# Router top-k for the sample sequence split into two half-sequence searches, with a merge in the expert stage

A Trainium2 kernel in raw Bass, reviewed for correctness before it was run.

## The reference

~~~python
import jax, jax.numpy as jnp
from jax import lax
import numpy as np
D_MODEL = 1024
BATCH = 1
SEQ = 256
DEPTH = 1
DEC_BATCH = 1
DEC_SEQ = 1024
PAST_LEN = 128
D_A = 1024
A_CHUNK = 128
A_GROUPS = 8
A_GROUP_DIM = D_A // A_GROUPS
D_B = 1024
B_HEAD_DIM = 128
B_HEADS = D_B // B_HEAD_DIM
B_CHUNK = 16
N_EXPERTS = 16
EXPERT_FF = 1024
CAPACITY_FACTOR = 2
EPS = 1e-6
SPLIT_SIZES = (D_A, D_A, D_B, D_B, D_B, D_B, D_B, D_MODEL, D_MODEL)
D_IN = 2 * D_A + 5 * D_B + 2 * D_MODEL
kernel_name = "hybrid_gmlp_hgrn2_ec_encoder"
def rmsnorm(x, g):
    xf = x.astype(jnp.float32)
    y = xf * lax.rsqrt(jnp.mean(xf * xf, axis=-1, keepdims=True) + EPS)
    return (y * g.astype(jnp.float32)).astype(x.dtype)
def split_cols(z):
    out = []
    start = 0
    for s in SPLIT_SIZES:
        out.append(z[..., start:start + s])
        start += s
    return out
def lower_bounds(lb_logits):
    p = jax.nn.softmax(lb_logits.astype(jnp.float32), axis=1)
    c = jnp.cumsum(p, axis=1)
    return c - c[:, :1]
def gmlp_branch(u, v, vnorm_g, w_s, b_s):
    Bn, L, _ = v.shape
    n = L // A_CHUNK
    v = rmsnorm(v, vnorm_g)
    vc = v.reshape(Bn, n, A_CHUNK, A_GROUPS, A_GROUP_DIM)
    s = jnp.einsum('gts,bnsgc->bntgc', w_s, vc) + b_s.T[None, None, :, :, None]
    return u * s.reshape(Bn, L, D_A)
def chunk_gla(q, k, v, g):
    Bn, H, L, K = q.shape
    V = v.shape[-1]
    n = L // B_CHUNK
    def to_chunks(t):
        return t.reshape(Bn, H, n, B_CHUNK, t.shape[-1]).transpose(2, 0, 1, 3, 4)
    tri = jnp.tril(jnp.ones((B_CHUNK, B_CHUNK), dtype=bool))[:, :, None]
    def step(S, inp):
        qt, kt, vt, gt = inp
        G = jnp.cumsum(gt, axis=2)
        G_last = G[:, :, -1:, :]
        o_inter = jnp.einsum('bhtk,bhkv->bhtv', qt * jnp.exp(G), S)
        D = G[:, :, :, None, :] - G[:, :, None, :, :]
        decay = jnp.exp(jnp.where(tri, D, -jnp.inf))
        A = jnp.einsum('bhtk,bhtsk->bhts', qt, decay * kt[:, :, None, :, :])
        o = o_inter + jnp.einsum('bhts,bhsv->bhtv', A, vt)
        S = jnp.exp(G_last[:, :, 0, :])[..., None] * S + jnp.einsum(
            'bhsk,bhsv->bhkv', kt * jnp.exp(G_last - G), vt)
        return S, o
    S0 = jnp.zeros((Bn, H, K, V), jnp.float32)
    _, o = lax.scan(step, S0, (to_chunks(q), to_chunks(k), to_chunks(v), to_chunks(g)))
    return o.transpose(1, 2, 0, 3, 4).reshape(Bn, H, L, V)
def hgrn2_branch(q, i, z_fwd, z_bwd, lb, onorm_g, g_out):
    Bn, L, _ = q.shape
    def heads(t):
        return t.astype(jnp.float32).reshape(Bn, L, B_HEADS, B_HEAD_DIM).transpose(0, 2, 1, 3)
    def gates(z, lb_dir):
        lbh = lb_dir.reshape(1, B_HEADS, 1, B_HEAD_DIM)
        zh = heads(z)
        log_f = jnp.logaddexp(jnp.log(lbh), jnp.log1p(-lbh) + jax.nn.log_sigmoid(zh))
        k = (1.0 - lbh) * jax.nn.sigmoid(-zh)
        return k, log_f
    def rev(t):
        return jnp.flip(t, axis=2)
    qh, vh = heads(q), heads(i)
    k_f, g_f = gates(z_fwd, lb[0])
    k_b, g_b = gates(z_bwd, lb[1])
    o = chunk_gla(jnp.concatenate([qh, rev(qh)], axis=1),
                  jnp.concatenate([k_f, rev(k_b)], axis=1),
                  jnp.concatenate([vh, rev(vh)], axis=1),
                  jnp.concatenate([g_f, rev(g_b)], axis=1))
    o = o[:, :B_HEADS] + rev(o[:, B_HEADS:])
    o = o * lax.rsqrt(jnp.mean(o * o, axis=-1, keepdims=True) + EPS) * onorm_g.astype(jnp.float32)
    o = o.transpose(0, 2, 1, 3).reshape(Bn, L, D_B).astype(g_out.dtype)
    return o * jax.nn.silu(g_out)
def expert_choice_ffn(x, w_r, w_g, w_u, w_d):
    Bn, L, D = x.shape
    T = Bn * L
    C = CAPACITY_FACTOR * T // N_EXPERTS
    xt = x.reshape(T, D)
    aff = jax.nn.softmax(jnp.einsum('td,de->te', xt, w_r).astype(jnp.float32), axis=-1)
    gate, idx = lax.top_k(aff.T, C)
    xe = xt[idx]
    h = jax.nn.silu(jnp.einsum('ecd,edf->ecf', xe, w_g)) * jnp.einsum('ecd,edf->ecf', xe, w_u)
    ye = jnp.einsum('ecf,efd->ecd', h, w_d) * gate[..., None].astype(x.dtype)
    y = jnp.zeros_like(xt).at[idx.reshape(-1)].add(ye.reshape(-1, D))
    return y.reshape(Bn, L, D)
def trunk(x, norm1_g, w_in, a_vnorm_g, a_spatial_w, a_spatial_b, b_lb_logits, b_onorm_g,
          w_branch_a, w_branch_b, w_out, norm2_g, w_router, w_exp_gate, w_exp_up,
          w_exp_down, final_g):
    lbs = lower_bounds(b_lb_logits)
    for l in range(DEPTH):
        h = rmsnorm(x, norm1_g[l])
        z = jnp.einsum('bld,de->ble', h, w_in[l])
        u, v, q, i, z_f, z_b, g_o, g_a, g_b = split_cols(z)
        ya = gmlp_branch(jax.nn.gelu(u), jax.nn.gelu(v), a_vnorm_g[l], a_spatial_w[l], a_spatial_b[l])
        yb = hgrn2_branch(q, i, z_f, z_b, lbs[:, l], b_onorm_g[l], g_o)
        m = (jax.nn.sigmoid(g_a) * jnp.einsum('bla,ad->bld', ya, w_branch_a[l])
             + jax.nn.sigmoid(g_b) * jnp.einsum('blc,cd->bld', yb, w_branch_b[l]))
        x = x + jnp.einsum('bld,de->ble', m, w_out[l])
        x = x + expert_choice_ffn(rmsnorm(x, norm2_g[l]), w_router[l], w_exp_gate[l],
                                  w_exp_up[l], w_exp_down[l])
    return rmsnorm(x, final_g)
def setup_inputs(seed: int = 0) -> dict:
    key = jax.random.key(seed)
    ks = jax.random.split(key, 20)
    f32 = jnp.float32
    def nrm(k, shape, scale):
        return jax.random.normal(k, shape, f32) * scale
    return {
        'x_prompt': nrm(ks[0], (BATCH, SEQ, D_MODEL), 1.0),
        'x_sample': nrm(ks[1], (DEC_BATCH, DEC_SEQ, D_MODEL), 1.0),
        'norm1_g': 1.0 + nrm(ks[2], (DEPTH, D_MODEL), 0.02),
        'w_in': nrm(ks[3], (DEPTH, D_MODEL, D_IN), D_MODEL ** -0.5),
        'a_vnorm_g': 1.0 + nrm(ks[4], (DEPTH, D_A), 0.02),
        'a_spatial_w': nrm(ks[5], (DEPTH, A_GROUPS, A_CHUNK, A_CHUNK), A_CHUNK ** -0.5),
        'a_spatial_b': 1.0 + nrm(ks[6], (DEPTH, A_GROUPS, A_CHUNK), 0.02),
        'b_lb_logits': 1.0 + nrm(ks[7], (2, DEPTH, D_B), 0.1),
        'b_onorm_g': 1.0 + nrm(ks[8], (DEPTH, B_HEAD_DIM), 0.02),
        'w_branch_a': nrm(ks[9], (DEPTH, D_A, D_MODEL), D_A ** -0.5),
        'w_branch_b': nrm(ks[10], (DEPTH, D_B, D_MODEL), D_B ** -0.5),
        'w_out': nrm(ks[11], (DEPTH, D_MODEL, D_MODEL), D_MODEL ** -0.5),
        'norm2_g': 1.0 + nrm(ks[12], (DEPTH, D_MODEL), 0.02),
        'w_router': nrm(ks[13], (DEPTH, D_MODEL, N_EXPERTS), D_MODEL ** -0.5),
        'w_exp_gate': nrm(ks[14], (DEPTH, N_EXPERTS, D_MODEL, EXPERT_FF), D_MODEL ** -0.5),
        'w_exp_up': nrm(ks[15], (DEPTH, N_EXPERTS, D_MODEL, EXPERT_FF), D_MODEL ** -0.5),
        'w_exp_down': nrm(ks[16], (DEPTH, N_EXPERTS, EXPERT_FF, D_MODEL), EXPERT_FF ** -0.5),
        'final_g': 1.0 + nrm(ks[17], (D_MODEL,), 0.02),
    }
def reference(x_prompt, x_sample, norm1_g, w_in, a_vnorm_g, a_spatial_w, a_spatial_b,
              b_lb_logits, b_onorm_g, w_branch_a, w_branch_b, w_out, norm2_g, w_router,
              w_exp_gate, w_exp_up, w_exp_down, final_g):
    y_prompt = trunk(x_prompt, norm1_g, w_in, a_vnorm_g, a_spatial_w, a_spatial_b, b_lb_logits,
                     b_onorm_g, w_branch_a, w_branch_b, w_out, norm2_g, w_router, w_exp_gate,
                     w_exp_up, w_exp_down, final_g)
    y_sample = trunk(x_sample, norm1_g, w_in, a_vnorm_g, a_spatial_w, a_spatial_b, b_lb_logits,
                     b_onorm_g, w_branch_a, w_branch_b, w_out, norm2_g, w_router, w_exp_gate,
                     w_exp_up, w_exp_down, final_g)
    return (y_prompt, y_sample)
_drawn_inputs = setup_inputs
def setup_inputs(seed=0):
    import zlib
    import numpy as np
    out = dict(_drawn_inputs(seed))
    spreads = {}
    factors = {'a_vnorm_g': 5.754,
     'a_spatial_b': 5.931,
     'b_onorm_g': 4.906,
     'norm2_g': 3.549,
     'final_g': 2.871}
    for name, (base, spread) in spreads.items():
        noise = np.random.default_rng([zlib.crc32(name.encode()), seed]).standard_normal(out[name].shape)
        drawn = base * np.exp(spread * noise) if base else spread * noise
        out[name] = __import__('jax').numpy.asarray(drawn.astype(out[name].dtype))
    for name, factor in factors.items():
        out[name] = (out[name] * factor).astype(out[name].dtype)
    return out
~~~

## The kernel before

This version passed the check below.

Parts that the change does not touch are left out, as marked.

~~~python
from contextlib import ExitStack
import concourse.bass as bass
from concourse import mybir
F32 = mybir.dt.float32
F32R = mybir.dt.float32r
U32 = mybir.dt.uint32
I32 = mybir.dt.int32
U8 = mybir.dt.uint8
ALU = mybir.AluOpType
ACT = mybir.ActivationFunctionType
AX = mybir.AxisListType
P = 128
D = 1024
KC = D // P
T_PROMPT = 256
T_SAMPLE = 1024
T = T_PROMPT + T_SAMPLE
NT = T // P
NT_PROMPT = T_PROMPT // P
GROUPS = D // P
HEADS = D // P
NE = 16
CAP_S = 2 * T_SAMPLE // NE
CAP_P = 2 * T_PROMPT // NE
SLOTS = CAP_S + CAP_P
EPS = 1e-6
PART = 320
PARTS = T // PART
LEVELS = 7
CREDIT = 8
COL_U, COL_V, COL_Q, COL_I, COL_ZF, COL_ZB, COL_GO, COL_GA, COL_GB = (j * D for j in range(9))
SEQS = ((0, NT_PROMPT), (NT_PROMPT, NT))
def cols(w, c0):
    return w.rearrange("(k p) n -> p k n", p=P)[:, :, bass.ds(c0, P)]
class Stage:
    def __init__(self, nc, name):
        self.nc, self.name, self.ctx, self.sems = nc, name, ExitStack(), []
        self.waited = None
# ... lines 39 to 41 left out
    def __exit__(self, *a):
        if self.sems and a[0] is None:
            for sem in self.sems:
                self.nc.gpsimd.sem_clear(sem)
                self.nc.release_semaphore(sem)
        return self.ctx.__exit__(*a)
    def sb(self, name, shape, dt=F32):
        return self.ctx.enter_context(self.nc.sbuf_tensor(f"{self.name}_{name}", shape, dt))
    def ps(self, name, shape, dt=F32):
        return self.ctx.enter_context(self.nc.psum_tensor(f"{self.name}_{name}", shape, dt))
    def sem(self, name):
        self.sems.append(self.nc.alloc_semaphore(f"{self.name}_{name}"))
# ... lines 54 to 62 left out
class WeightStream:
# ... lines 64 to 83 left out
    def back(self, slots, t):
        return next(d for d in range(1, self.per + 1) if slots[(t - d) % self.per] == slots[t])
    def load(self, sp, r, t, src):
        n = self.per * r + t - self.back(self.raw_slot, t)
        sp.wait_ge(self.hi_ready, n + 1 + CREDIT)
        sp.wait_ge(self.lo_ready, n + 1 + CREDIT)
        self.st.stand(sp)
        sp.dma_start(self.raw[self.raw_slot[t]][:], src).then_inc(self.loaded[self.raw_slot[t]], 16)
    def split_hi(self, nc, act, r, t):
        rs, s = self.raw_slot[t], self.slot[t]
# ... lines 94 to 103 left out
    def multiply(self, nc, pe, r, t, part, x_hi, x_lo, rows=None):
# ... lines 105 to 110 left out
        for k in range(KC):
# ... lines 112 to 115 left out
            mm = nc.tensor.matmul(out, self.lo[s][:, k, :], x_hi[:, k, c], start=False, stop=(k == KC - 1))
        mm.then_inc(self.group_done, 1)
    def result(self, eng, r, t, part):
        g = PARTS * t + part
# ... lines 120 to 135 left out
def norm_in(nc, C, x_prompt, x_sample, norm1_g, h_hi, h_lo, next_tile):
    PAIRS = NT // 2
    with Stage(nc, "n1") as st:
# ... lines 139 to 149 left out
        with st.block() as block:
            @block.sync
            def _(sp):
                sp.dma_start(x[:, 0:2, :], x_prompt.rearrange("b (t p) d -> p (b t) d", p=P)).then_inc(x_loaded[0], 16)
                sp.dma_start(gain[:], norm1_g.broadcast_to([P, D])).then_inc(gain_loaded, 16)
                xs = x_sample.rearrange("b (t p) d -> p (b t) d", p=P)
                for j in range(1, PAIRS):
# ... lines 157 to 186 left out
            def _(dve):
                def scale(t):
                    dve.wait_ge(ssq_ready, t + 1)
                    nc.vector.tensor_scalar(var[:, t:t + 1], ssq[:, t:t + 1], 1.0 / D, EPS, ALU.mult,
                                            ALU.add).then_inc(var_ready, 1)
                    dve.wait_ge(std_ready, t + 1)
                    nc.vector.reciprocal(rstd[:, t:t + 1], std[:, t:t + 1]).then_inc(rstd_ready, 1)
# ... lines 194 to 196 left out
                    nc.vector.scalar_tensor_tensor(out=xn[:, t % 2, :], in0=x[:, t, :], scalar=rstd[:, t:t + 1],
                                                   in1=gain[:], op0=ALU.mult, op1=ALU.mult).then_inc(xn_ready, 1)
                dve.wait_ge(gain_loaded, 16)
                scale(0)
# ... lines 201 to 208 left out
            def _(pe):
                for t in range(NT):
# ... lines 211 to 213 left out
                    for k in range(KC):
                        mm = nc.tensor.transpose(xT[:, t % 2, k, :], xn[:, t % 2, k * P:(k + 1) * P], C.ident[:])
                    mm.then_inc(xT_ready, 1)
def constants(nc, C, st, b_lb_logits, b_onorm_g, a_vnorm_g):
    C.ident = st.sb("ident", [P, P])
# ... lines 219 to 225 left out
    with Stage(nc, "const") as s:
# ... lines 227 to 233 left out
        with s.block() as block:
# ... lines 235 to 241 left out
            def _(pool):
# ... lines 243 to 246 left out
                for l in range(LEVELS):
# ... lines 248 to 250 left out
                    nc.gpsimd.affine_select(out=blocks, in_=ones, compare_op=ALU.is_ge, fill=0.0, base=0,
                                            pattern=[[-b, P // b], [0, b]], channel_multiplier=1).then_inc(half, 1)
                pool.wait_ge(half, LEVELS)
                for l in range(LEVELS):
# ... lines 255 to 290 left out
def hgrn2(nc, C, w_in, h_hi, h_lo, yb_dram, next_tile):
    order = (COL_I, COL_Q, COL_ZF, COL_ZB, COL_GO)
    TI, TQ, TZF, TZB, TGO = range(5)
    with Stage(nc, "hg") as st:
        W = WeightStream(st, len(order), C.first_tile)
        q, vT, v, so, A, Kt_f, Kt_b = (st.sb(n, [P, T]) for n in ("q", "vT", "v", "so", "A", "Kt_f", "Kt_b"))
        f_f, f_b, tot_f, tot_b = (st.sb(n, [P, T]) for n in ("f_f", "f_b", "tot_f", "tot_b"))
        Q = st.sb("Q", [P, 2, T])
# ... lines 299 to 305 left out
        G = st.ps("G", [P, 6, 4, P])
# ... lines 307 to 320 left out
        STEPS = 13
        DIAG, KTF, KTB, STATE, OUT, ONES = 0, 8, 9, 10, 11, 12
        NQ = 2 * (LEVELS + 1)
        NY = 3
# ... lines 325 to 660 left out
def gmlp(nc, C, w_in, w_s, b_s, h_hi, h_lo, ya_dram, next_tile):
    PER, ROUNDS = 2, GROUPS // 2
    with Stage(nc, "gm") as st:
        W = WeightStream(st, PER, C.first_tile)
# ... lines 665 to 674 left out
        G = st.ps("G", [P, 6, 4, P])
# ... lines 676 to 848 left out
class RowSplit:
    def __init__(self, st, src, ring, parts, hi, lo):
        self.src, self.ring, self.hi, self.lo = src, ring, hi, lo
        n = T // parts
# ... lines 853 to 855 left out
    def load(self, sp):
        for i, (k, c) in enumerate(self.pieces):
# ... lines 858 to 861 left out
            b = i % len(self.ring)
            sp.dma_start(self.ring[b], self.src[k * P:(k + 1) * P, c]).then_inc(self.loaded[b], 16)
    def split_hi(self, nc, act, i):
        k, c = self.pieces[i]
# ... lines 866 to 879 left out
def merge(nc, C, name, w_in, col_gate, w_branch, y_dram, m_in, m_out, h_hi, h_lo, next_tile):
    PER = 2
    GATE, BRANCH = 0, 1
    with Stage(nc, name) as st:
        W = WeightStream(st, PER, C.first_tile)
# ... lines 885 to 914 left out
        def dve_round(dve, r):
# ... lines 916 to 919 left out
            for part in range(PARTS):
                c = slice(part * PART, (part + 1) * PART)
                out, free = W.result(dve, r, BRANCH, part)
                nc.vector.tensor_tensor(m[:, c], out, sg[:, c], ALU.mult).then_inc(free, 1)
                if adds:
                    W_done = PARTS // 2 * (PER * r + BRANCH) + part // 2 + 1 + CREDIT
                    dve.wait_ge(W.bank_free[(PARTS * BRANCH + part) % 2], W_done)
                    nc.vector.tensor_tensor(m[:, c], m[:, c], m_prev[:, c], ALU.add).then_inc(s["added"], 1)
        with st.block() as block:
            @block.sync
# ... lines 930 to 970 left out
            def _(pe):
                W.pe_credit(pe)
                def pe_round(r, first):
                    for part in range(PARTS):
                        W.multiply(nc, pe, r, GATE, part, h_hi, h_lo)
# ... lines 976 to 989 left out
def residual(nc, C, x_prompt, x_sample, w_out, m_dram, x2):
    PER, ROUNDS = 2, KC // 2
    with Stage(nc, "wo") as st:
        W = WeightStream(st, PER)
# ... lines 994 to 996 left out
        G = st.ps("G", [P, 6, 4, P])
# ... lines 998 to 1001 left out
        def pe_turn(pe, r, t):
            W.moved(pe, r, t)
            pe.wait_ge(s["added"], PER * r + t - 1 + CREDIT)
            for c in range(NT):
                mm = nc.tensor.transpose(Gc[:, 12 * t + c, :], o[t][:, c * P:(c + 1) * P], C.ident[:])
            mm.then_inc(s["turned"], 1)
        def pe_round(pe, r, first):
            for t in range(PER):
                for part in range(PARTS):
# ... lines 1011 to 1013 left out
        def act_round(act, r, last):
            for t in range(PER):
                if not (last and t == PER - 1):
                    W.split_hi(nc, act, r + t, (t + 1) % PER)
                act.wait_ge(s["turned"], PER * r + t - 1 + CREDIT)
                for part in range(PARTS):
                    out, free = W.result(act, r, t, part)
                    nc.scalar.activation(o[t][:, part * PART:(part + 1) * PART], out, ACT.Copy).then_inc(free, 1)
        with st.block() as block:
            @block.sync
            def _(sp):
                for t in range(PER):
                    W.load(sp, 0, t, cols(w_out, t * P))
                rows.load(sp)
                sp.dma_start(x2[:, 0:NT_PROMPT, :], x_prompt.rearrange("b (t p) d -> p (b t) d", p=P)).then_inc(s["x_loaded"], 16)
                sp.dma_start(x2[:, NT_PROMPT:NT, :], x_sample.rearrange("b (t p) d -> p (b t) d", p=P)).then_inc(s["x_loaded"], 16)
                with sp.Fori(1, ROUNDS) as r:
                    for t in range(PER):
# ... lines 1032 to 1057 left out
                pe_turn(pe, ROUNDS - 1, 1)
            @block.vector
            def _(dve):
                dve.sem_inc(s["added"], CREDIT)
                rows.split_lo(dve, nc.vector, 1, rows.lo_odd)
                dve.wait_ge(s["x_loaded"], 32)
                with dve.Fori(0, ROUNDS) as r:
                    for t in range(PER):
                        n = PER * r + t
                        dve.wait_ge(s["turned"], n + 1 + CREDIT)
                        x = x2[:, :, bass.ds(n * P, P)]
                        nc.vector.tensor_tensor(x, Gc[:, 12 * t:12 * t + NT, :], x, ALU.add).then_inc(s["added"], 1)
def route(nc, C, norm2_g, w_router, x2, x3, h2, aff):
    PAIRS = NT // 2
    with Stage(nc, "rt") as st:
        gain, junk = st.sb("gain", [P, D]), st.sb("junk", [P, D])
        wr = st.sb("wr", [P, KC, NE])
        h = st.sb("h", [P, NT, D])
        hT = st.sb("hT", [P, 2, KC, P])
        ssq, var, std, rstd, top, total, inv = (st.sb(n, [P, NT]) for n in ("ssq", "var", "std", "rstd", "top", "total", "inv"))
        shifted, expo, prob = (st.sb(n, [P, NT, NE]) for n in ("shifted", "expo", "prob"))
        turned = st.ps("turned", [P, 2, KC, P])
        logits_bank = st.ps("logits", [P, 512])
        logits = logits_bank[:, 0:NT * NE].rearrange("p (t e) -> p t e", e=NE)
        affT = st.ps("affT", [P, 3 * 512])
        s = {n: st.sem(n) for n in ("loaded", "x3_stored", "ssq_ready", "var_ready", "std_ready", "rstd_ready",
                                    "h_ready", "h_turned", "hT_ready", "logits_ready", "top_ready", "shifted_ready",
                                    "exp_ready", "total_ready", "inv_ready", "prob_ready", "aff_turned", "h_stored")}
        def wide(x):
            return x[:].unsqueeze(2).broadcast_to([P, NT, NE])
        with st.block() as block:
            @block.sync
            def _(sp):
                sp.dma_start(gain[:], norm2_g.broadcast_to([P, D])).then_inc(s["loaded"], 16)
                sp.dma_start(wr[:], w_router.rearrange("(k p) e -> p k e", p=P)).then_inc(s["loaded"], 16)
                for dst, a, z in ((x3[0], 0, NT_PROMPT), (x3[1], NT_PROMPT, NT)):
                    sp.dma_start(dst.rearrange("(t p) d -> p t d", p=P), x2[:, a:z, :]).then_inc(s["x3_stored"], 16)
                h2_rows = [x.rearrange("(t p) d -> p t d", p=P) for x in h2]
                for j in range(PAIRS):
                    sp.wait_ge(s["h_ready"], 2 * j + 2)
                    dst = h2_rows[0] if j == 0 else h2_rows[1][:, 2 * j - 2:2 * j, :]
                    sp.dma_start(dst, h[:, 2 * j:2 * j + 2, :]).then_inc(s["h_stored"], 16)
                sp.wait_ge(s["x3_stored"], 32)
                sp.wait_ge(s["h_stored"], 16 * PAIRS)
            @block.scalar
            def _(act):
                def square(t):
                    if t:
                        act.wait_ge(s["ssq_ready"], t)
                    nc.scalar.activation(junk[:], x2[:, t, :], ACT.Square, accum_out=ssq[:, t:t + 1]).then_inc(s["ssq_ready"], 1)
                def root(t):
                    act.wait_ge(s["var_ready"], t + 1)
# ... lines 1110 to 1113 left out
                for t in range(NT):
# ... lines 1115 to 1119 left out
                    if t >= 2:
                        act.wait_ge(s["logits_ready"], t - 1)
                    nc.scalar.activation(hT[:, t % 2], turned[:, t % 2], ACT.Copy).then_inc(s["hT_ready"], 1)
                act.wait_ge(s["shifted_ready"], 1)
                nc.scalar.activation(expo[:], shifted[:], ACT.Exp).then_inc(s["exp_ready"], 1)
            @block.tensor
            def _(pe):
                def logit(t):
                    pe.wait_ge(s["hT_ready"], t + 1)
                    for k in range(KC):
                        mm = nc.tensor.matmul(logits[:, t, :], hT[:, t % 2, k, :], wr[:, k, :], start=(k == 0), stop=(k == KC - 1))
                    mm.then_inc(s["logits_ready"], 1)
                for t in range(NT):
                    pe.wait_ge(s["h_ready"], t + 1)
                    if t >= 2:
                        pe.wait_ge(s["hT_ready"], t - 1)
                    for k in range(KC):
                        mm = nc.tensor.transpose(turned[:, t % 2, k, :], h[:, t, k * P:(k + 1) * P], C.ident[:])
                    mm.then_inc(s["h_turned"], 1)
                    if t:
                        logit(t - 1)
                logit(NT - 1)
                pe.wait_ge(s["prob_ready"], 1)
                for t in range(NT):
                    mm = nc.tensor.transpose(affT[0:NE, t * P:(t + 1) * P], prob[:, t, :], C.ident[:])
                mm.then_inc(s["aff_turned"], 1)
            @block.vector
            def _(dve):
                def variance(t):
                    dve.wait_ge(s["ssq_ready"], t + 1)
                    nc.vector.tensor_scalar(var[:, t:t + 1], ssq[:, t:t + 1], 1.0 / D, EPS, ALU.mult, ALU.add).then_inc(s["var_ready"], 1)
                variance(0)
                dve.wait_ge(s["loaded"], 32)
                for t in range(NT):
                    c = slice(t, t + 1)
                    if t + 1 < NT:
                        variance(t + 1)
                    dve.wait_ge(s["std_ready"], t + 1)
                    nc.vector.reciprocal(rstd[:, c], std[:, c]).then_inc(s["rstd_ready"], 1)
                    dve.wait_ge(s["rstd_ready"], t + 1)
                    nc.vector.scalar_tensor_tensor(out=h[:, t, :], in0=x2[:, t, :], scalar=rstd[:, c], in1=gain[:],
                                                   op0=ALU.mult, op1=ALU.mult).then_inc(s["h_ready"], 1)
                dve.wait_ge(s["logits_ready"], NT)
                nc.vector.tensor_reduce(top[:], logits, AX.X, ALU.max).then_inc(s["top_ready"], 1)
                dve.wait_ge(s["top_ready"], 1)
                nc.vector.tensor_tensor(shifted[:], logits, wide(top), ALU.subtract).then_inc(s["shifted_ready"], 1)
                dve.wait_ge(s["exp_ready"], 1)
                nc.vector.tensor_reduce(total[:], expo[:], AX.X, ALU.add).then_inc(s["total_ready"], 1)
                dve.wait_ge(s["total_ready"], 1)
                nc.vector.reciprocal(inv[:], total[:]).then_inc(s["inv_ready"], 1)
                dve.wait_ge(s["inv_ready"], 1)
                nc.vector.tensor_tensor(prob[:], expo[:], wide(inv), ALU.mult).then_inc(s["prob_ready"], 1)
                dve.wait_ge(s["aff_turned"], 1)
                nc.vector.tensor_copy(aff[:], affT[0:NE, 0:T])
def experts(nc, C, aff, h2, x3, w_g, w_u, w_d):
    WAVES_S, WAVES_P = CAP_S // 8, CAP_P // 8
    TILES = 3 * KC
    FIRST_DOWN = 2 * KC
    WIDTH = 2 * P
    PIECES = 3 * D // WIDTH
    RAW = PIECES // 2
    FIRST_DOWN_PIECE = 2 * D // WIDTH
    RING, BANKS = 12, 3
    AHEAD = 10
    DVE_AHEAD = 6
    BANKX = 3
    CR = TILES
    TURN_X = FIRST_DOWN + 2
    ADD, GATHER = 1, 3
    def piece_of(t):
        if t < FIRST_DOWN:
            j, which = t // 2, t % 2
            return 2 * (j // 2) + which, (j % 2) * P
        j = t - FIRST_DOWN
        return FIRST_DOWN_PIECE + j // 2, (j % 2) * P
    def lo_done(e, t):
        return s["w_lo_pool"] if t % 2 else s["w_lo_dve"], TILES // 2 * e + t // 2 + 1
    with Stage(nc, "ex") as st:
        val_s, val_p = st.sb("val_s", [NE, CAP_S]), st.sb("val_p", [NE, CAP_P])
        idx_s, idx_p = st.sb("idx_s", [NE, CAP_S], U32), st.sb("idx_p", [NE, CAP_P], U32)
        idxf_s, idxf_p = st.sb("idxf_s", [NE, CAP_S]), st.sb("idxf_p", [NE, CAP_P])
        gate_s, gate_p = st.sb("gate_s", [P, NE]), st.sb("gate_p", [CAP_P, NE])
        col_s, col_p = st.sb("col_s", [P, NE], U32), st.sb("col_p", [CAP_P, NE], U32)
        cur_s, cur_p = st.sb("cur_s", [P, 1], U32), st.sb("cur_p", [CAP_P, 1], U32)
        out_s, out_p = st.sb("out_s", [P, 1], U32), st.sb("out_p", [CAP_P, 1], U32)
        raw = [st.sb(f"raw{p}", [P, KC, WIDTH]) for p in range(RAW)]
        w_hi = [st.sb(f"w_hi{i}", [P, KC, P], F32R) for i in range(RING)]
        w_lo = [st.sb(f"w_lo{i}", [P, KC, P], F32R) for i in range(RING)]
        x_s, x_p = st.sb("x_s", [P, D]), st.sb("x_p", [CAP_P, D])
        xT = st.sb("xT", [P, KC, 2 * SLOTS], F32R)
        hT = st.sb("hT", [P, KC, 2 * SLOTS], F32R)
        gs, sig, us = (st.sb(n, [P, 2, SLOTS]) for n in ("gs", "sig", "us"))
        yT = st.sb("yT", [P, 2, SLOTS])
        y_s, y_p = st.sb("y_s", [P, D]), st.sb("y_p", [CAP_P, D])
        out = [st.ps(f"out{i}", [P, 512]) for i in range(BANKS)]
        X = st.ps("X", [P, 3, 512])
        Y = [st.ps(f"Y{b}", [P, 4, P]) for b in range(2)]
        s = {n: st.sem(n) for n in (
            "max_found", "index_found", "replaced", "listed", "turned", "columns_ready", "cur_ready", "gathered_s",
            "gathered_p", "x_turned", "xT_hi", "xT_lo", "w_hi_ready", "w_lo_dve", "w_lo_pool", "tile_done",
            "summed", "sig_ready", "u_gated", "h_made", "h_hi_ready", "h_ready", "y_turned", "y_moved", "out_ready",
            "added_s", "added_p")}
        loaded = [st.sem(f"loaded{p}") for p in range(RAW)]
        def sp_load(sp, e, p):
            w = (w_g, w_u)[p % 2] if p < FIRST_DOWN_PIECE else w_d
            c = (p // 2 if p < FIRST_DOWN_PIECE else p - FIRST_DOWN_PIECE) * WIDTH
            src = w[bass.ds(e, 1), :, c:c + WIDTH].rearrange("a (k p) n -> p (a k) n", p=P)
            sp.dma_start(raw[p % RAW][:], src).then_inc(loaded[p % RAW], 16)
        def sp_reload(sp, e, p):
            old_e, old_p = (e, p - RAW) if p >= RAW else (e - 1, p + RAW)
            tiles = [t for t in range(TILES) if piece_of(t)[0] == old_p]
            for parity in {t % 2 for t in tiles}:
                sp.wait_ge(*lo_done(old_e, max(t for t in tiles if t % 2 == parity)))
                st.stand(sp)
            sp_load(sp, e, p)
# ... lines 1235 to 1247 left out
        def act_x(act, e):
            act.wait_ge(s["x_turned"], e + 1)
            for b in range(3):
                ks, src = x_chunks(b)
                nc.scalar.activation(xT[:, ks, 0:SLOTS], src, ACT.Copy).then_inc(s["xT_hi"], 1)
        def dve_x(dve, e):
            for b in range(3):
# ... lines 1255 to 1258 left out
        def act_sigmoid(act, e, j):
            act.wait_ge(s["summed"], TILES * e + 2 * j + 1 + CR)
            act.wait_ge(s["h_made"], KC * e + j - 1 + CR)
            nc.scalar.activation(sig[:, j % 2, :], gs[:, j % 2, :], ACT.Sigmoid).then_inc(s["sig_ready"], 1)
        def act_move_y(act, e, d, first):
            act.wait_ge(s["y_turned"], KC * e + d + 1)
            if d == 0 and not first:
# ... lines 1266 to 1269 left out
            nc.scalar.activation(y_s[:, c], Y[d % 2][:, 0, :], ACT.Copy, scale=gate_s[:, bass.ds(e, 1)])
            nc.scalar.activation(y_p[:, c], Y[d % 2][0:CAP_P, 1, :], ACT.Copy, scale=gate_p[:, bass.ds(e, 1)]).then_inc(s["y_moved"], 1)
        def act_expert(act, e, first, last):
            for t in range(TILES):
                if t == FIRST_DOWN - 1:
# ... lines 1275 to 1288 left out
            if last:
                act_move_y(act, e, KC - 1, first)
        def dve_sum(dve, e, t, first):
            halves = out[t % BANKS][:, 0:2 * SLOTS].rearrange("p (two c) -> p c two", two=2)
            if t < FIRST_DOWN:
# ... lines 1294 to 1301 left out
            dve.wait_ge(s["tile_done"], TILES * e + t + 1 + CR)
            nc.vector.tensor_reduce(dst, halves, AX.X, ALU.add).then_inc(s["summed"], 1)
        def dve_gate(dve, e, j):
            u, g = us[:, j % 2, :], gs[:, j % 2, :]
            dve.wait_ge(s["summed"], TILES * e + 2 * j + 2 + CR)
            nc.vector.tensor_tensor(u, u, g, ALU.mult).then_inc(s["u_gated"], 1)
        def dve_h(dve, e, j):
            u = us[:, j % 2, :]
            dve.wait_ge(s["u_gated"], KC * e + j + 1 + CR)
            dve.wait_ge(s["sig_ready"], KC * e + j + 1)
            nc.vector.tensor_tensor(u, u, sig[:, j % 2, :], ALU.mult).then_inc(s["h_made"], 1)
            dve.wait_ge(s["h_made"], KC * e + j + 1 + CR)
            nc.vector.tensor_copy(hT[:, j, 0:SLOTS], u).then_inc(s["h_hi_ready"], 1)
            dve.wait_ge(s["h_hi_ready"], KC * e + j + 1)
            nc.vector.tensor_tensor(hT[:, j, SLOTS:], u, hT[:, j, 0:SLOTS].bitcast(F32),
                                    ALU.subtract).then_inc(s["h_ready"], 1)
        def dve_expert(dve, e, first, last):
            for t in range(TILES):
                n = t + DVE_AHEAD
# ... lines 1321 to 1331 left out
        def pool_gather(pool, e):
            nc.gpsimd.tensor_copy(cur_s[:], col_s[:, bass.ds(e, 1)])
            nc.gpsimd.tensor_copy(cur_p[:], col_p[:, bass.ds(e, 1)]).then_inc(s["cur_ready"], 1)
            pool.wait_ge(s["cur_ready"], e + 1)
            st.stand(pool)
            nc.gpsimd.indirect_dma_start(x_s[:], None, h2[1], bass.IndirectOffsetOnAxis(ap=cur_s[:], axis=0)).then_inc(s["gathered_s"], 16)
            nc.gpsimd.indirect_dma_start(x_p[:], None, h2[0], bass.IndirectOffsetOnAxis(ap=cur_p[:], axis=0)).then_inc(s["gathered_p"], 16)
        def pool_add(pool, e, first):
            if not first:
                pool.wait_ge(s["added_s"], 16 * e)
                pool.wait_ge(s["added_p"], 16 * e)
            nc.gpsimd.tensor_copy(out_s[:], col_s[:, bass.ds(e, 1)])
            nc.gpsimd.tensor_copy(out_p[:], col_p[:, bass.ds(e, 1)]).then_inc(s["out_ready"], 1)
            pool.wait_ge(s["out_ready"], e + 1)
            pool.wait_ge(s["y_moved"], KC * (e + 1) + CR)
            st.stand(pool)
            nc.gpsimd.indirect_dma_start(x3[1], bass.IndirectOffsetOnAxis(ap=out_s[:], axis=0), y_s[:], None,
                                         compute_op=ALU.add).then_inc(s["added_s"], 16)
            nc.gpsimd.indirect_dma_start(x3[0], bass.IndirectOffsetOnAxis(ap=out_p[:], axis=0), y_p[:], None,
                                         compute_op=ALU.add).then_inc(s["added_p"], 16)
        def pool_expert(pool, e, first, last):
            for t in range(TILES):
                n = t + AHEAD
# ... lines 1355 to 1358 left out
                if t == GATHER and not last:
                    pool.wait_ge(s["x_turned"], e + 1)
                    pool.wait_ge(s["gathered_s"], 16 * (e + 1))
                    pool.wait_ge(s["gathered_p"], 16 * (e + 1))
                    pool_gather(pool, e + 1)
        def pe_turn_x(pe, e):
            pe.wait_ge(s["gathered_s"], 16 * (e + 1))
            pe.wait_ge(s["gathered_p"], 16 * (e + 1))
            for k in range(KC):
                dst = X[:, k // BANKX, (k % BANKX) * SLOTS:(k % BANKX + 1) * SLOTS]
                nc.tensor.transpose(dst[:, 0:CAP_S], x_s[:, k * P:(k + 1) * P], C.ident[:])
                mm = nc.tensor.transpose(dst[:, CAP_S:], x_p[:, k * P:(k + 1) * P], C.ident[0:CAP_P, 0:CAP_P])
            mm.then_inc(s["x_turned"], 1)
        def pe_turn_y(pe, e, d):
            pe.wait_ge(s["summed"], TILES * e + FIRST_DOWN + d + 1 + CR)
            pe.wait_ge(s["y_moved"], KC * e + d - 1 + CR)
            nc.tensor.transpose(Y[d % 2][:, 0, :], yT[:, d % 2, 0:CAP_S], C.ident[:])
            nc.tensor.transpose(Y[d % 2][0:CAP_P, 1, :], yT[:, d % 2, CAP_S:], C.ident[:]).then_inc(s["y_turned"], 1)
        def pe_tile(pe, e, t):
            i, bank = t % RING, out[t % BANKS]
# ... lines 1379 to 1382 left out
            B = xT if t < FIRST_DOWN else hT
            for k in range(KC):
# ... lines 1385 to 1387 left out
                mm = nc.tensor.matmul(bank[:, SLOTS:2 * SLOTS], w_lo[i][:, k, :], B[:, k, 0:SLOTS], start=False,
                                      stop=(k == KC - 1))
            mm.then_inc(s["tile_done"], 1)
        def pe_expert(pe, e, first, last):
            for t in range(TILES):
                pe_tile(pe, e, t)
# ... lines 1394 to 1399 left out
            if last:
                pe_turn_y(pe, e, KC - 1)
        def find(dve, work, val, idx, waves, done):
            for w in range(waves):
                c = slice(8 * w, 8 * w + 8)
                if done + w:
                    dve.wait_ge(s["replaced"], done + w)
                nc.vector.max(val[:, c], work).then_inc(s["max_found"], 1)
                dve.wait_ge(s["max_found"], done + w + 1)
                nc.vector.max_index(idx[:, c], val[:, c], work).then_inc(s["index_found"], 1)
                dve.wait_ge(s["index_found"], done + w + 1)
                nc.vector.match_replace(work, val[:, c], work, -1.0).then_inc(s["replaced"], 1)
        lists = ((val_s, gate_s, CAP_S, out[0]), (idxf_s, col_s, CAP_S, out[1]),
                 (val_p, gate_p, CAP_P, out[2]), (idxf_p, col_p, CAP_P, X[:, 0, :]))
        with st.block() as block:
            @block.sync
            def _(sp):
                for p in range(RAW):
                    sp_load(sp, 0, p)
                for p in range(RAW, PIECES):
                    sp_reload(sp, 0, p)
                with sp.Fori(1, NE) as e:
                    for p in range(PIECES):
                        sp_reload(sp, e, p)
                sp.wait_ge(s["added_s"], 16 * NE)
                sp.wait_ge(s["added_p"], 16 * NE)
            @block.scalar
            def _(act):
                act.sem_inc(s["y_moved"], CR)
                for t in range(AHEAD):
                    split_hi(act, 0, t)
                act_x(act, 0)
                act_expert(act, 0, True, False)
                with act.Fori(1, NE - 1) as e:
                    act_expert(act, e, False, False)
                act_expert(act, NE - 1, False, True)
            @block.gpsimd
            def _(pool):
                for t in range(1, AHEAD, 2):
                    split_lo(pool, nc.gpsimd, 0, t)
                pool.wait_ge(s["columns_ready"], 4)
                pool_gather(pool, 0)
                pool_expert(pool, 0, True, False)
                with pool.Fori(1, NE - 1) as e:
                    pool_expert(pool, e, False, False)
                pool_expert(pool, NE - 1, False, True)
                pool_add(pool, NE - 1, False)
            @block.tensor
            def _(pe):
                pe.sem_inc(s["tile_done"], CR)
                pe.wait_ge(s["listed"], 2)
                for src, _, cap, dst in lists:
                    nc.tensor.transpose(dst[0:cap, 0:NE], src[:], C.ident[0:NE, 0:NE]).then_inc(s["turned"], 1)
                pe_turn_x(pe, 0)
                pe_expert(pe, 0, True, False)
                with pe.Fori(1, NE - 1) as e:
                    pe_expert(pe, e, False, False)
                pe_expert(pe, NE - 1, False, True)
            @block.vector
            def _(dve):
                for n in ("summed", "u_gated", "h_made"):
                    dve.sem_inc(s[n], CR)
                find(dve, aff[:, T_PROMPT:], val_s, idx_s, WAVES_S, 0)
                find(dve, aff[:, 0:T_PROMPT], val_p, idx_p, WAVES_P, WAVES_S)
                nc.vector.tensor_copy(idxf_s[:], idx_s[:]).then_inc(s["listed"], 1)
                nc.vector.tensor_copy(idxf_p[:], idx_p[:]).then_inc(s["listed"], 1)
                for n, (_, dst, cap, src) in enumerate(lists):
                    dve.wait_ge(s["turned"], n + 1)
                    nc.vector.tensor_copy(dst[0:cap, :], src[0:cap, 0:NE]).then_inc(s["columns_ready"], 1)
                for t in range(0, DVE_AHEAD, 2):
                    split_lo(dve, nc.vector, 0, t)
                dve_x(dve, 0)
                dve_expert(dve, 0, True, False)
                with dve.Fori(1, NE - 1) as e:
                    dve_expert(dve, e, False, False)
                dve_expert(dve, NE - 1, False, True)
def norm_out(nc, C, x3, final_g, y_prompt, y_sample):
    with Stage(nc, "no") as st:
        x = st.sb("x", [P, NT, D])
        gain, junk = st.sb("gain", [P, D]), st.sb("junk", [P, D])
        ssq, var, std, rstd = (st.sb(n, [P, NT]) for n in ("ssq", "var", "std", "rstd"))
# ... lines 1481 to 1485 left out
        with st.block() as block:
            @block.sync
            def _(sp):
                for t in range(NT):
                    sp.dma_start(x[:, t, :], rows(x3, t)).then_inc(x_loaded[t], 16)
                    if t == 0:
                        sp.dma_start(gain[:], final_g.rearrange("(a d) -> a d", a=1).broadcast_to([P, D])).then_inc(s["gain_loaded"], 16)
                for t in range(NT):
                    sp.wait_ge(s["y_ready"], t + 1)
# ... lines 1495 to 1510 left out
            def _(dve):
                def variance(t):
                    dve.wait_ge(s["ssq_ready"], t + 1)
                    nc.vector.tensor_scalar(var[:, t:t + 1], ssq[:, t:t + 1], 1.0 / D, EPS, ALU.mult, ALU.add).then_inc(s["var_ready"], 1)
                variance(0)
                dve.wait_ge(s["gain_loaded"], 16)
                for t in range(NT):
# ... lines 1518 to 1522 left out
                    nc.vector.scalar_tensor_tensor(out=x[:, t, :], in0=x[:, t, :], scalar=rstd[:, t:t + 1], in1=gain[:],
                                                   op0=ALU.mult, op1=ALU.mult).then_inc(s["y_ready"], 1)
def build(nc, I, y_prompt, y_sample):
    class C:
        pass
    def scratch(name, shape):
        return nc.dram_tensor(name, shape, F32).ap()
# ... lines 1530 to 1532 left out
    w_in = I["w_in"][0]
    with Stage(nc, "all") as top:
        constants(nc, C, top, I["b_lb_logits"], I["b_onorm_g"], I["a_vnorm_g"])
        with Stage(nc, "trunk") as st:
            h_hi = st.sb("h_hi", [P, KC, T], F32R)
            h_lo = st.sb("h_lo", [P, KC, T], F32R)
            C.first_tile = weight_buffers(st, 0)
            norm_in(nc, C, I["x_prompt"], I["x_sample"], I["norm1_g"], h_hi, h_lo, cols(w_in, COL_V))
            gmlp(nc, C, w_in, I["a_spatial_w"][0], I["a_spatial_b"][0], h_hi, h_lo, ya, cols(w_in, COL_GA))
            merge(nc, C, "ma", w_in, COL_GA, I["w_branch_a"][0], ya, None, m_a, h_hi, h_lo, cols(w_in, COL_I))
            hgrn2(nc, C, w_in, h_hi, h_lo, yb, cols(w_in, COL_GB))
            merge(nc, C, "mb", w_in, COL_GB, I["w_branch_b"][0], yb, m_a, m_ab, h_hi, h_lo, None)
        aff = top.sb("aff", [NE, T])
        with Stage(nc, "mixed") as st:
            x2 = st.sb("x2", [P, NT, D])
            residual(nc, C, I["x_prompt"], I["x_sample"], I["w_out"][0], m_ab, x2)
            route(nc, C, I["norm2_g"], I["w_router"][0], x2, x3, h2, aff)
        experts(nc, C, aff, h2, x3, I["w_exp_gate"][0], I["w_exp_up"][0], I["w_exp_down"][0])
        norm_out(nc, C, x3, I["final_g"], y_prompt, y_sample)
_INS = ["x_prompt", "x_sample", "norm1_g", "w_in", "a_vnorm_g", "a_spatial_w", "a_spatial_b", "b_lb_logits",
        "b_onorm_g", "w_branch_a", "w_branch_b", "w_out", "norm2_g", "w_router", "w_exp_gate", "w_exp_up",
        "w_exp_down", "final_g"]
_OUTS = [((1, T_PROMPT, D), "float32"), ((1, T_SAMPLE, D), "float32")]
def kernel(**inputs):
    import numpy as _np
    import concourse.bacc as _bacc
    from concourse import mybir as _mybir
    from concourse.bass_utils import run_bass_kernel_spmd as _run
    nc = _bacc.Bacc("TRN2", target_bir_lowering=False, num_devices=1)
    arrays, aps = {}, {}
    for name in _INS:
        a = _np.ascontiguousarray(inputs[name])
        arrays[f"in_{name}_dram"] = a
        aps[name] = nc.dram_tensor(f"in_{name}_dram", a.shape, _mybir.dt.from_np(a.dtype), kind="ExternalInput").ap()
    outs = [nc.dram_tensor(f"out_{i}_dram", shape, _mybir.dt.from_np(_np.dtype(dtype)), kind="ExternalOutput").ap()
# ... lines 1568 to 1572 left out
~~~

## The change

The serial top-128 search over 1024 sample tokens on 16 partitions is shortened by giving each expert two rows of 512 tokens on 32 partitions, so each wave scans half as many columns. The router writes its probabilities so that one transpose per tile pair yields both halves. Each half gives a sorted list of 128. After the transpose to columns, the second list is reversed by a matmul with an anti-diagonal matrix, and an elementwise maximum against the first keeps the best 128, with a predicated copy choosing the matching token index.

~~~diff
--- before.py
+++ after.py
@@ -22,8 +22,9 @@
 NE = 16
 CAP_S = 2 * T_SAMPLE // NE
 CAP_P = 2 * T_PROMPT // NE
 SLOTS = CAP_S + CAP_P
+HALF_S = T_SAMPLE // 2
 EPS = 1e-6
 PART = 320
 PARTS = T // PART
 LEVELS = 7
@@ -1066,21 +1067,22 @@
                         n = PER * r + t
                         dve.wait_ge(s["turned"], n + 1 + CREDIT)
                         x = x2[:, :, bass.ds(n * P, P)]
                         nc.vector.tensor_tensor(x, Gc[:, 12 * t:12 * t + NT, :], x, ALU.add).then_inc(s["added"], 1)
-def route(nc, C, norm2_g, w_router, x2, x3, h2, aff):
+def route(nc, C, norm2_g, w_router, x2, x3, h2, aff_p, aff_s):
     PAIRS = NT // 2
     with Stage(nc, "rt") as st:
         gain, junk = st.sb("gain", [P, D]), st.sb("junk", [P, D])
         wr = st.sb("wr", [P, KC, NE])
         h = st.sb("h", [P, NT, D])
         hT = st.sb("hT", [P, 2, KC, P])
         ssq, var, std, rstd, top, total, inv = (st.sb(n, [P, NT]) for n in ("ssq", "var", "std", "rstd", "top", "total", "inv"))
-        shifted, expo, prob = (st.sb(n, [P, NT, NE]) for n in ("shifted", "expo", "prob"))
+        shifted, expo = (st.sb(n, [P, NT, NE]) for n in ("shifted", "expo"))
+        prob_p, prob_s = st.sb("prob_p", [P, NT_PROMPT, NE]), st.sb("prob_s", [P, HALF_S // P, 2, NE])
         turned = st.ps("turned", [P, 2, KC, P])
         logits_bank = st.ps("logits", [P, 512])
         logits = logits_bank[:, 0:NT * NE].rearrange("p (t e) -> p t e", e=NE)
-        affT = st.ps("affT", [P, 3 * 512])
+        affT_p, affT_s = st.ps("affT_p", [P, 512]), st.ps("affT_s", [P, 512])
         s = {n: st.sem(n) for n in ("loaded", "x3_stored", "ssq_ready", "var_ready", "std_ready", "rstd_ready",
                                     "h_ready", "h_turned", "hT_ready", "logits_ready", "top_ready", "shifted_ready",
                                     "exp_ready", "total_ready", "inv_ready", "prob_ready", "aff_turned", "h_stored")}
         def wide(x):
@@ -1138,11 +1140,14 @@
                     mm.then_inc(s["h_turned"], 1)
                     if t:
                         logit(t - 1)
                 logit(NT - 1)
-                pe.wait_ge(s["prob_ready"], 1)
-                for t in range(NT):
-                    mm = nc.tensor.transpose(affT[0:NE, t * P:(t + 1) * P], prob[:, t, :], C.ident[:])
+                pe.wait_ge(s["prob_ready"], 2)
+                for t in range(NT_PROMPT):
+                    nc.tensor.transpose(affT_p[0:NE, t * P:(t + 1) * P], prob_p[:, t, :], C.ident[:])
+                for t in range(HALF_S // P):
+                    mm = nc.tensor.transpose(affT_s[0:2 * NE, t * P:(t + 1) * P],
+                                             prob_s[:, t].rearrange("p h e -> p (h e)"), C.ident[:])
                 mm.then_inc(s["aff_turned"], 1)
             @block.vector
             def _(dve):
                 def variance(t):
@@ -1167,12 +1172,19 @@
                 nc.vector.tensor_reduce(total[:], expo[:], AX.X, ALU.add).then_inc(s["total_ready"], 1)
                 dve.wait_ge(s["total_ready"], 1)
                 nc.vector.reciprocal(inv[:], total[:]).then_inc(s["inv_ready"], 1)
                 dve.wait_ge(s["inv_ready"], 1)
-                nc.vector.tensor_tensor(prob[:], expo[:], wide(inv), ALU.mult).then_inc(s["prob_ready"], 1)
+                nc.vector.tensor_tensor(prob_p[:], expo[:, 0:NT_PROMPT, :], wide(inv)[:, 0:NT_PROMPT, :],
+                                        ALU.mult).then_inc(s["prob_ready"], 1)
+                halves = "p (h t) e -> p h t e"
+                nc.vector.tensor_tensor(prob_s[:].rearrange("p t h e -> p h t e"),
+                                        expo[:, NT_PROMPT:, :].rearrange(halves, h=2),
+                                        inv[:, NT_PROMPT:].rearrange("p (h t) -> p h t", h=2).unsqueeze(3).broadcast_to([P, 2, HALF_S // P, NE]),
+                                        ALU.mult).then_inc(s["prob_ready"], 1)
                 dve.wait_ge(s["aff_turned"], 1)
-                nc.vector.tensor_copy(aff[:], affT[0:NE, 0:T])
-def experts(nc, C, aff, h2, x3, w_g, w_u, w_d):
+                nc.vector.tensor_copy(aff_p[:], affT_p[0:NE, 0:T_PROMPT])
+                nc.vector.tensor_copy(aff_s[:], affT_s[0:2 * NE, 0:HALF_S])
+def experts(nc, C, aff_p, aff_s, h2, x3, w_g, w_u, w_d):
     WAVES_S, WAVES_P = CAP_S // 8, CAP_P // 8
     TILES = 3 * KC
     FIRST_DOWN = 2 * KC
     WIDTH = 2 * P
@@ -1194,11 +1206,14 @@
         return FIRST_DOWN_PIECE + j // 2, (j % 2) * P
     def lo_done(e, t):
         return s["w_lo_pool"] if t % 2 else s["w_lo_dve"], TILES // 2 * e + t // 2 + 1
     with Stage(nc, "ex") as st:
-        val_s, val_p = st.sb("val_s", [NE, CAP_S]), st.sb("val_p", [NE, CAP_P])
-        idx_s, idx_p = st.sb("idx_s", [NE, CAP_S], U32), st.sb("idx_p", [NE, CAP_P], U32)
-        idxf_s, idxf_p = st.sb("idxf_s", [NE, CAP_S]), st.sb("idxf_p", [NE, CAP_P])
+        val_s, val_p = st.sb("val_s", [2 * NE, CAP_S]), st.sb("val_p", [NE, CAP_P])
+        idx_s, idx_p = st.sb("idx_s", [2 * NE, CAP_S], U32), st.sb("idx_p", [NE, CAP_P], U32)
+        idxf_s, idxf_p = st.sb("idxf_s", [2 * NE, CAP_S]), st.sb("idxf_p", [NE, CAP_P])
+        first, second = st.sb("first", [P, 2, NE]), st.sb("second", [P, 2, NE])
+        flip_part, flip = st.sb("flip_part", [P, P]), st.sb("flip", [P, P])
+        wins, wins_mask, best = st.sb("wins", [P, NE]), st.sb("wins_mask", [P, NE], U8), st.sb("best", [P, NE])
         gate_s, gate_p = st.sb("gate_s", [P, NE]), st.sb("gate_p", [CAP_P, NE])
         col_s, col_p = st.sb("col_s", [P, NE], U32), st.sb("col_p", [CAP_P, NE], U32)
         cur_s, cur_p = st.sb("cur_s", [P, 1], U32), st.sb("cur_p", [CAP_P, 1], U32)
         out_s, out_p = st.sb("out_s", [P, 1], U32), st.sb("out_p", [CAP_P, 1], U32)
@@ -1214,9 +1229,9 @@
         out = [st.ps(f"out{i}", [P, 512]) for i in range(BANKS)]
         X = st.ps("X", [P, 3, 512])
         Y = [st.ps(f"Y{b}", [P, 4, P]) for b in range(2)]
         s = {n: st.sem(n) for n in (
-            "max_found", "index_found", "replaced", "listed", "turned", "columns_ready", "cur_ready", "gathered_s",
+            "flip_half", "flip_ready", "merge_step", "flipped", "max_found", "index_found", "replaced", "listed", "turned", "columns_ready", "cur_ready", "gathered_s",
             "gathered_p", "x_turned", "xT_hi", "xT_lo", "w_hi_ready", "w_lo_dve", "w_lo_pool", "tile_done",
             "summed", "sig_ready", "u_gated", "h_made", "h_hi_ready", "h_ready", "y_turned", "y_moved", "out_ready",
             "added_s", "added_p")}
         loaded = [st.sem(f"loaded{p}") for p in range(RAW)]
@@ -1408,10 +1423,26 @@
                 dve.wait_ge(s["max_found"], done + w + 1)
                 nc.vector.max_index(idx[:, c], val[:, c], work).then_inc(s["index_found"], 1)
                 dve.wait_ge(s["index_found"], done + w + 1)
                 nc.vector.match_replace(work, val[:, c], work, -1.0).then_inc(s["replaced"], 1)
-        lists = ((val_s, gate_s, CAP_S, out[0]), (idxf_s, col_s, CAP_S, out[1]),
-                 (val_p, gate_p, CAP_P, out[2]), (idxf_p, col_p, CAP_P, X[:, 0, :]))
+        lists = ((val_s, CAP_S, out[0]), (idxf_s, CAP_S, out[1]), (val_p, CAP_P, out[2]), (idxf_p, CAP_P, X[:, 0, :]))
+        flipped = Y[0][:, 0, 0:2 * NE]
+        def merge_halves(dve):
+            for n, add in enumerate((0.0, float(HALF_S))):
+                dve.wait_ge(s["turned"], n + 1)
+                nc.vector.tensor_copy(first[:, n, :], out[n][:, 0:NE]).then_inc(s["merge_step"], 1)
+                nc.vector.tensor_scalar(second[:, n, :], out[n][:, NE:2 * NE], add, None, ALU.add).then_inc(s["merge_step"], 1)
+            dve.wait_ge(s["flipped"], 1)
+            dve.wait_ge(s["merge_step"], 4)
+            nc.vector.tensor_tensor(wins[:], first[:, 0, :], flipped[:, 0:NE], ALU.is_ge).then_inc(s["merge_step"], 1)
+            nc.vector.tensor_tensor(gate_s[:], first[:, 0, :], flipped[:, 0:NE], ALU.max).then_inc(s["columns_ready"], 1)
+            nc.vector.tensor_copy(best[:], flipped[:, NE:2 * NE]).then_inc(s["merge_step"], 1)
+            dve.wait_ge(s["merge_step"], 5)
+            nc.vector.tensor_copy(wins_mask[:], wins[:]).then_inc(s["merge_step"], 1)
+            dve.wait_ge(s["merge_step"], 7)
+            nc.vector.copy_predicated(best[:], wins_mask[:], first[:, 1, :]).then_inc(s["merge_step"], 1)
+            dve.wait_ge(s["merge_step"], 8)
+            nc.vector.tensor_copy(col_s[:], best[:]).then_inc(s["columns_ready"], 1)
         with st.block() as block:
             @block.sync
             def _(sp):
                 for p in range(RAW):
@@ -1434,8 +1465,13 @@
                     act_expert(act, e, False, False)
                 act_expert(act, NE - 1, False, True)
             @block.gpsimd
             def _(pool):
+                nc.gpsimd.affine_select(out=flip_part[:], in_=C.ones[:], compare_op=ALU.is_ge, fill=0.0, base=1 - CAP_S,
+                                        pattern=[[1, P]], channel_multiplier=1).then_inc(s["flip_half"], 1)
+                pool.wait_ge(s["flip_half"], 1)
+                nc.gpsimd.affine_select(out=flip[:], in_=flip_part[:], compare_op=ALU.is_ge, fill=0.0, base=CAP_S - 1,
+                                        pattern=[[-1, P]], channel_multiplier=-1).then_inc(s["flip_ready"], 1)
                 for t in range(1, AHEAD, 2):
                     split_lo(pool, nc.gpsimd, 0, t)
                 pool.wait_ge(s["columns_ready"], 4)
                 pool_gather(pool, 0)
@@ -1447,10 +1483,14 @@
             @block.tensor
             def _(pe):
                 pe.sem_inc(s["tile_done"], CR)
                 pe.wait_ge(s["listed"], 2)
-                for src, _, cap, dst in lists:
-                    nc.tensor.transpose(dst[0:cap, 0:NE], src[:], C.ident[0:NE, 0:NE]).then_inc(s["turned"], 1)
+                for src, cap, dst in lists:
+                    n = src.shape[0]
+                    nc.tensor.transpose(dst[0:cap, 0:n], src[:], C.ident[0:n, 0:n]).then_inc(s["turned"], 1)
+                pe.wait_ge(s["flip_ready"], 1)
+                pe.wait_ge(s["merge_step"], 4)
+                nc.tensor.matmul(flipped, flip[:], second[:].rearrange("p a e -> p (a e)"), start=True, stop=True).then_inc(s["flipped"], 1)
                 pe_turn_x(pe, 0)
                 pe_expert(pe, 0, True, False)
                 with pe.Fori(1, NE - 1) as e:
                     pe_expert(pe, e, False, False)
@@ -1458,15 +1498,16 @@
             @block.vector
             def _(dve):
                 for n in ("summed", "u_gated", "h_made"):
                     dve.sem_inc(s[n], CR)
-                find(dve, aff[:, T_PROMPT:], val_s, idx_s, WAVES_S, 0)
-                find(dve, aff[:, 0:T_PROMPT], val_p, idx_p, WAVES_P, WAVES_S)
+                find(dve, aff_s[:], val_s, idx_s, WAVES_S, 0)
+                find(dve, aff_p[:], val_p, idx_p, WAVES_P, WAVES_S)
                 nc.vector.tensor_copy(idxf_s[:], idx_s[:]).then_inc(s["listed"], 1)
                 nc.vector.tensor_copy(idxf_p[:], idx_p[:]).then_inc(s["listed"], 1)
-                for n, (_, dst, cap, src) in enumerate(lists):
+                merge_halves(dve)
+                for n, dst in ((2, gate_p), (3, col_p)):
                     dve.wait_ge(s["turned"], n + 1)
-                    nc.vector.tensor_copy(dst[0:cap, :], src[0:cap, 0:NE]).then_inc(s["columns_ready"], 1)
+                    nc.vector.tensor_copy(dst[:], lists[n][2][0:CAP_P, 0:NE]).then_inc(s["columns_ready"], 1)
                 for t in range(0, DVE_AHEAD, 2):
                     split_lo(dve, nc.vector, 0, t)
                 dve_x(dve, 0)
                 dve_expert(dve, 0, True, False)
@@ -1541,14 +1582,14 @@
             gmlp(nc, C, w_in, I["a_spatial_w"][0], I["a_spatial_b"][0], h_hi, h_lo, ya, cols(w_in, COL_GA))
             merge(nc, C, "ma", w_in, COL_GA, I["w_branch_a"][0], ya, None, m_a, h_hi, h_lo, cols(w_in, COL_I))
             hgrn2(nc, C, w_in, h_hi, h_lo, yb, cols(w_in, COL_GB))
             merge(nc, C, "mb", w_in, COL_GB, I["w_branch_b"][0], yb, m_a, m_ab, h_hi, h_lo, None)
-        aff = top.sb("aff", [NE, T])
+        aff_p, aff_s = top.sb("aff_p", [NE, T_PROMPT]), top.sb("aff_s", [2 * NE, HALF_S])
         with Stage(nc, "mixed") as st:
             x2 = st.sb("x2", [P, NT, D])
             residual(nc, C, I["x_prompt"], I["x_sample"], I["w_out"][0], m_ab, x2)
-            route(nc, C, I["norm2_g"], I["w_router"][0], x2, x3, h2, aff)
-        experts(nc, C, aff, h2, x3, I["w_exp_gate"][0], I["w_exp_up"][0], I["w_exp_down"][0])
+            route(nc, C, I["norm2_g"], I["w_router"][0], x2, x3, h2, aff_p, aff_s)
+        experts(nc, C, aff_p, aff_s, h2, x3, I["w_exp_gate"][0], I["w_exp_up"][0], I["w_exp_down"][0])
         norm_out(nc, C, x3, I["final_g"], y_prompt, y_sample)
 _INS = ["x_prompt", "x_sample", "norm1_g", "w_in", "a_vnorm_g", "a_spatial_w", "a_spatial_b", "b_lb_logits",
         "b_onorm_g", "w_branch_a", "w_branch_b", "w_out", "norm2_g", "w_router", "w_exp_gate", "w_exp_up",
         "w_exp_down", "final_g"]
~~~

## The check

The check is the build for the chip, then a run in the instruction-level simulator with its race detector on. The run must end, and the outputs must be finite and agree with the reference within bounds. The ways it can end:

A. it passes
B. a data race: two accesses to the same memory (SBUF, PSUM or DRAM) that nothing orders, a PSUM bank conflict among them
C. a semaphore race: a wait that different increments can meet, or an increment or clear that is not ordered with a wait and can change what the wait sees
D. deadlock or hang: instructions wait on each other for ever, whether the build finds the cycle, the simulator stops, or the run times out
E. NaN or inf turns up in an output or on the way
F. wrong values: finite, but they differ from the reference by more than the check allows
G. a read of memory that was never written or still holds another tile's data, or an access out of bounds
H. the build refuses the kernel: no space, an operand or instruction that the hardware rules do not allow, or a check of the builder such as low-precision accumulation
I. the chip stops the program with an error

## The review, before the run

**Algorithm.** `find` leaves both lists in descending order. For two such lists `a` and `b` of 128, the values `max(a[i], b[127-i])` are exactly the top 128 of the union. Slot order changes, but gate and index stay paired per slot, and gather and scatter-add do not care about order. On a tie `is_ge` takes the first half, which has the lower token index.

**Layout.** `prob_s[p, t, h, e]` takes `expo` tile `2 + 4h + t`, so `aff_s[16h+e, 128t+p]` is sample token `512h + 128t + p`. After the list transpose, columns 0:16 are half 0 and 16:32 are half 1. The `tensor_scalar` adds 0 to the values and 512 to the indices of half 1. Correct.

**Flip matrix.** The first select keeps `p + i - 127 >= 0` and the second keeps `127 - i - p >= 0`, leaving ones only at `p + i = 127`. The matmul therefore returns `second[127-i]`. Operands are F32 rather than F32R, and each sum is one product by 1.0 plus zeros. Indices up to 1023 stay exact into the U32 copy.

**merge_step.** DVE alone increments it: four `first`/`second` writes (4), `wins` (5), `best` (6), `wins_mask` (7), predicated copy (8). PE waits for 4 before reading `second`. DVE waits for 4 before `wins`, 5 before `wins_mask`, 7 before `copy_predicated` (so both `best` and the mask are done) and 8 before `col_s`. Every same-engine read after write is covered.

**columns_ready.** `gate_s`, `col_s`, `gate_p` and `col_p` give 4, and Pool still waits for 4.

**Other semaphores.** `prob_ready` is raised twice and PE waits for 2. `turned` still gets four increments. `flip_half`, `flip_ready` and `flipped` each have one increment and waits for 1.

**Deadlock.** The chain is `listed`, transposes, `turned`, four merge steps, flip matmul, `flipped`, columns, gather. Pool builds `flip` before anything it waits for from another engine. There is no cycle.

**PSUM in route.** `turned` takes 4 banks, logits 1, `affT_p` 1 and `affT_s` 1 (4 × 128 = 512 columns), so 7 of 8.

**PSUM in experts.** 3 + 3 + 2 banks are unchanged. `flipped` borrows bank `Y[0]`, and its last reader is `best`. PE's next writes to `out`, `X` and `Y` follow `pe_turn_x`, which waits for `gathered_s` and `gathered_p`; those gathers follow `columns_ready` 4, after all these reads. While DVE reads `out[0]` or `out[1]`, PE writes only other banks.

**SBUF.** `aff` shrinks from 5120 to 3072 bytes per partition. The new expert tensors add about 1.4 KiB. `val_s` and its companions gain partitions, not bytes. `prob_p` plus `prob_s` equals the old `prob`.

**Operand rules.** `wins` and `gate_s` take one SBUF and one PSUM input, all starting at partition 0. The `prob_s` multiply has exactly three free dimensions per operand: output steps 16, 32, 1; `expo` 64, 16, 1; `inv` 4, 1, 0. The Trainium skill's page on DVE scalar operands names the tensor-tensor layout as three 3-D patterns, so this fits.

**Uninitialised reads.** The list transposes fill 128 × 32 of `out[0]` and `out[1]`. `flip`, `second` and `best` are fully written before they are read. `C.ident[0:n, 0:n]` follows each list's row count.

**Least trust.** `in_=C.ones[:]` needs a [P, P] tensor of exactly 1.0, and its definition is in omitted lines. The `ones` view in `constants` and the `ONES` step in `hgrn2` suggest that it exists. A different value would scale the flipped probabilities and indices. Next come the argument order of `copy_predicated`, its U8 mask, and `tensor_scalar` with `None` and no second operation. `U8` was already defined in the passing version, which suggests masks of that dtype are already in use.

A 89%, B 2%, C 1%, D 1%, E 0.5%, F 2.5%, G 1%, H 2.5%, I 0.5%.

Forecast: A

## The result

The version passed the check.

## Which parts matter

Each of these was run through the same check:

- the change without its part at lines 1438 to 1452 (from `for t in range(1, AHEAD, 2):`) of the kernel before: was refused by the build ("ValueError: not enough values to unpack (expected 4, got 3) /   line 1601, in kernel: build(nc, aps, *outs) /   line 1582, in build: experts(nc, C, aff_p, aff_s, h2, x3, I["w_exp_gate"][0], I["w_exp_up"][0], I["w_exp_down"][0])")

## Why

**The reversal decides the values.** `find` emits each half's 128 values in descending order. Taking `max(a[i], b[127-i])` over i gives exactly the best 128 of the union. A pairwise maximum without the reversal would not. For example, if every entry of one list beat every entry of the other, the result would still be right, but for interleaved lists it could drop a winner and keep a loser.

The matrix comes from two selects, with `base=1 - CAP_S` and `base=CAP_S - 1`. Together they keep only `p + i = 127`. An offset of one in either base would leave an empty matrix or extra diagonals (not run).

**Row coverage.** `flip` multiplies every row of `second`, by zero for all but one. A row never written could hold NaN and spread it to every output. CAP_S is 128, so the transposes fill all 128 partitions of `out[0]` and `out[1]`, columns 0 to 31, and both writes to `second` cover them.

**The merge counter.** Only DVE raises `merge_step`.
- The four copies make 4, which releases PE's matmul. The count cannot pass 4 before that, because DVE waits on `flipped` before issuing `wins`.
- `wins` makes 5, `best` 6 and `wins_mask` 7.
- `dve.wait_ge(s["merge_step"], 7)` covers both the mask and `best` before `copy_predicated`. A wait for 6 would leave the mask unordered (not run).
- The predicated copy makes 8, awaited before `col_s`.

**Pool's place in the cycle.** In code order, Pool raises `flip_ready` and only later reaches `pool.wait_ge(s["columns_ready"], 4)`. PE waits for `flip_ready` before the flip matmul, and DVE waits for `flipped` before raising `columns_ready`. Building `flip` after Pool's wait would close a cycle of Pool, DVE and PE (not run).

**The borrowed PSUM bank.** `flipped` lies in `Y[0]`. DVE reads it for `wins`, `gate_s` and `best`, and all three are finished or counted by the time `columns_ready` is 4. Pool gathers only after that, and PE's `pe_turn_x` waits for both gathers. So PE's next writes to `X`, `out` and `Y` follow the merge's reads, as well as the reads of `out[2]` and of bank 0 of `X`.

**One PSUM input per VectorE instruction.** The Trainium skill's PSUM page says a second PSUM tensor input is read as zeros, with no error. The merge copies the first half into `first` in SBUF, so `wins` and `gate_s` each take one SBUF and one PSUM operand. Comparing `out[0]` directly with `flipped` would break that rule (not run).

**Layout agreement.** `prob_s` interleaves so that column `16h + e` of each transpose's input is half h of expert e. The list transpose returns those as columns 0 to 15 and 16 to 31. `float(HALF_S)` is added only to the second half's indices (n = 1). Swapping h and e in `prob_s` alone would mix experts with halves (not run).

**What the run with a part left out shows.** It restored the old list loop and also dropped Pool's two selects, PE's flip matmul and the three waits that go with them, and the build stopped at "not enough values to unpack (expected 4, got 3)". That shows only that the three-field `lists` and its loop must change together. It says nothing about the flip matrix or the waits.

**Not settled.** The definition of `C.ones` is in lines left out. The pass fits a full block of 1.0 but does not show the code. The run with a part left out dropped three waits but stopped in the build at the list loop, so no run tested a missing wait and the need for each one rests on reading. Whether the check's data contain equal probabilities across the two halves is also not shown.

## On a chip

The pass leaves open whether a chip's fp32 matmul by the 0/1 matrix returns the token indices, up to 1023, exactly before the copy to U32; a small error there could select another token. The Trainium skill's TensorE page states fp32 accumulation into PSUM but nothing about the exactness of fp32 operands, so this doubt rests on the code alone.

## The review in hindsight

The forecast was right. The deciding steps were the proof that `max(a[i], b[127-i])` is the top 128, the full count of `merge_step` from 4 to 8, and the chain that keeps PE out of `Y[0]`: "those gathers follow `columns_ready` 4, after all these reads". Placing Pool's build of `flip` before its wait on `columns_ready` closed the deadlock question (the only wait inside that build is on Pool's own `flip_half`), and working out the element steps of the `prob_s` multiply closed the question of that multiply's operand layout.

The place named as least trusted, `C.ones`, depends on lines left out. The pass fits the assumption made there. The run with a part left out tested only the tuple shape of `lists`, so it neither adds to nor takes from the ordering argument.

One thin spot is real: the review says the operands are "F32 rather than F32R, and each sum is one product by 1.0 plus zeros", and takes exact indices from that. No line of code or page shows how fp32 operands are multiplied. The simulator's pass supports the conclusion for the simulator only.

## What to carry to other kernels

When a search is split and its sorted lists are merged, prove the merge rule first, then follow value and index through every transpose to the same slot. When a PSUM bank is borrowed for a setup step, name its last reader and the chain of waits that holds back the next writer. For a step that several engines share, check that the engine making a helper operand does so before its own first wait on the result. Check that each VectorE instruction takes at most one tensor input from PSUM, since the skill says a second PSUM input is read as zeros with no error.
